# A change to a kernel

A Trainium2 kernel in Tile. Each change is traced through the code before it is run; then its result is given, and at the end why.

## The inputs

From the reference program:

~~~python
D_MODEL = 1024
BATCH = 1
SEQ = 1024
DEPTH = 2
N_MIXERS = 2
GRID_W = 64
EPS = 1e-6
ATT_HEADS = 8
ATT_KV_HEADS = 2
ATT_HEAD_DIM = 128
ATT_GROUP = ATT_HEADS // ATT_KV_HEADS
ATT_Q_BLOCK = 128
ROPE_THETA = 10000.0
ATT_Q_W = ATT_HEADS * ATT_HEAD_DIM
ATT_KV_W = ATT_KV_HEADS * ATT_HEAD_DIM
ATT_IN_W = 2 * ATT_Q_W + 2 * ATT_KV_W
GDN_QK_HEADS = 8
GDN_V_HEADS = 16
GDN_DK = 128
GDN_DV = 128
GDN_CONV = 5
GDN_CHUNK = 64
GDN_QK_W = GDN_QK_HEADS * GDN_DK
GDN_V_W = GDN_V_HEADS * GDN_DV
GDN_CONV_W = 2 * GDN_QK_W + GDN_V_W
GDN_IN_W = GDN_CONV_W + GDN_V_W + 4 * GDN_V_HEADS
D_FF = 2816
FFN_CONV = 3
kernel_name = "hybrid_axial_gqa_gated_deltanet_convffn_encoder"
_drawn_inputs = setup_inputs
def setup_inputs(seed: int = 0) -> dict:
    key = jax.random.key(seed)
    ks = jax.random.split(key, 24)
    n_attn = (DEPTH + N_MIXERS - 1) // N_MIXERS
    n_gdn = DEPTH // N_MIXERS
    f32 = jnp.float32
    def w(k, shape, fan_in):
        return jax.random.normal(k, shape, f32) * (fan_in ** -0.5)
    def gain(k, shape):
        return 1.0 + 0.02 * jax.random.normal(k, shape, f32)
    a_log = jnp.log(jax.random.uniform(ks[12], (n_gdn, 2, GDN_V_HEADS), f32, 1.0, 16.0))
    dt = jnp.exp(jax.random.uniform(ks[13], (n_gdn, 2, GDN_V_HEADS), f32,
                                    float(np.log(1e-3)), float(np.log(1e-1))))
    dt_bias = dt + jnp.log(-jnp.expm1(-dt))
    return {
        "x": jax.random.normal(ks[0], (BATCH, SEQ, D_MODEL), f32),
        "norm_mix": gain(ks[1], (DEPTH, D_MODEL)),
        "norm_ffn": gain(ks[2], (DEPTH, D_MODEL)),
        "norm_final": gain(ks[3], (D_MODEL,)),
        "attn_w_in": w(ks[4], (n_attn, D_MODEL, ATT_IN_W), D_MODEL),
        "attn_q_norm": gain(ks[5], (n_attn, ATT_HEAD_DIM)),
        "attn_k_norm": gain(ks[6], (n_attn, ATT_HEAD_DIM)),
        "attn_w_out": w(ks[7], (n_attn, ATT_Q_W, D_MODEL), ATT_Q_W),
        "gdn_w_in": w(ks[8], (n_gdn, D_MODEL, GDN_IN_W), D_MODEL),
        "gdn_conv_w": w(ks[9], (n_gdn, GDN_CONV, GDN_CONV_W), GDN_CONV),
        "gdn_conv_b": 0.02 * jax.random.normal(ks[10], (n_gdn, GDN_CONV_W), f32),
        "gdn_a_log": a_log,
        "gdn_dt_bias": dt_bias,
        "gdn_o_norm": gain(ks[14], (n_gdn, GDN_DV)),
        "gdn_w_out": w(ks[15], (n_gdn, GDN_V_W, D_MODEL), GDN_V_W),
        "ffn_w_up": w(ks[16], (DEPTH, D_MODEL, 2 * D_FF), D_MODEL),
        "ffn_conv_w": w(ks[17], (DEPTH, FFN_CONV, 2 * D_FF), FFN_CONV),
        "ffn_conv_b": 0.02 * jax.random.normal(ks[18], (DEPTH, 2 * D_FF), f32),
        "ffn_w_down": w(ks[19], (DEPTH, D_FF, D_MODEL), D_FF),
    }
def setup_inputs(seed=0):
    import zlib
    import numpy as np
    out = dict(_drawn_inputs(seed))
    spreads = {}
    factors = {'norm_mix': 3.372,
     'norm_final': 9.017,
     'attn_q_norm': 8.0,
     'attn_k_norm': 8.0,
     'gdn_conv_b': 3.17,
     'gdn_o_norm': 16.215,
     'norm_ffn': 4.991,
     'ffn_conv_b': 5.049}
    for name, (base, spread) in spreads.items():
        noise = np.random.default_rng([zlib.crc32(name.encode()), seed]).standard_normal(out[name].shape)
        drawn = base * np.exp(spread * noise) if base else spread * noise
        out[name] = __import__('jax').numpy.asarray(drawn.astype(out[name].dtype))
    for name, factor in factors.items():
        out[name] = (out[name] * factor).astype(out[name].dtype)
    return out
~~~

## The kernel

This version passes the check below. Parts that the changes do not touch are left out, as marked.

~~~python
# ... lines 1 to 4 stand in the diff
from concourse import mybir
from concourse.bass_utils import run_bass_kernel_spmd
F32 = mybir.dt.float32
F32R = mybir.dt.float32r
F16 = mybir.dt.float16
AF = mybir.ActivationFunctionType
ALU = mybir.AluOpType
AX = mybir.AxisListType
PSUM = bass.MemoryType.PSUM
DRAM = bass.MemoryType.DRAM
P = 128
S = 1024
D = 1024
KT = D // P
NC = S // P
NH = 8
EPS = 1e-6
NFF = 22
FF_GROUPS = (6, 6, 6, 4)
H2 = S // 2
HALVES = (slice(0, H2), slice(H2, S))
Q32 = [slice(32 * i, 32 * i + 32) for i in range(4)]
def flat(t):
    return t.rearrange("p a b -> p (a b)")
class Trunk:
    def __init__(self, ctx, tc, ap):
        self.tc, self.nc, self.ap = tc, tc.nc, ap
        nc = self.nc
        pool = lambda **k: ctx.enter_context(tc.tile_pool(**k))
# ... lines 34 to 40 stand in the diff
        self.power = self.const.tile([P, 16], F32, name="power")
        nc.vector.memset(self.power, -0.5)
        self.gain_mix = self.load("norm_mix", [P, 2, KT])
        self.gain_ffn = self.load("norm_ffn", [P, 2, KT])
        self.gain_final = self.load("norm_final", [P, KT])
    def load(self, name, shape, pool=None, src=None, bufs=None):
        t = (pool or self.const).tile(list(shape), F32, name=name, bufs=bufs)
        self.nc.sync.dma_start(out=t, in_=self.ap[name] if src is None else src)
        return t
    def big(self):
# ... lines 51 to 56 stand in the diff
            setattr(self, n, ctx.enter_context(self.tc.tile_pool(name=n, bufs=b, space=PSUM)))
        return ctx
    def spill(self, name, src, shape=(P, S)):
        t = self.dram.tile(list(shape), F32, name=name)
        self.nc.sync.dma_start(out=t, in_=src)
        return t
    def split(self, src, hi, lo):
        self.nc.scalar.copy(out=hi, in_=src)
        self.nc.vector.tensor_tensor(out=lo, in0=src, in1=hi.bitcast(F32), op=ALU.subtract)
    def weights(self, src):
        kt, n = src.shape[1], src.shape[2]
        step = H2 // n
        out = []
        for k in range(0, kt, step):
            c = min(step, kt - k)
            raw = self.wp.tile([P, H2], F32, name="w_raw", bufs=2)[:, :c * n]
            hi = self.wp.tile([P, H2], F32R, name="w_hi")[:, :c * n]
            lo = self.wp.tile([P, H2], F32R, name="w_lo")[:, :c * n]
            self.nc.sync.dma_start(out=raw, in_=src[:, k:k + c].rearrange("p k n -> p (k n)"))
            self.split(raw, hi, lo)
            out += [(hi[:, i * n:(i + 1) * n], lo[:, i * n:(i + 1) * n]) for i in range(c)]
        return out
    def dense(self, acc, w, ys, halves=HALVES):
        n = len(ys)
        one = len(halves) == 1
        for k, ((hi, lo), (yh, yl)) in enumerate(zip(w, ys)):
            for t, (a, y) in enumerate(((hi, yh), (hi, yl), (lo, yh))):
                for hs in halves:
                    self.nc.tensor.matmul(acc if one else acc[:, hs], lhsT=a, rhs=y[:, hs],
                                          start=(k == 0 and t == 0), stop=(k == n - 1 and t == 2))
    def pair(self, pool, tag="y", w=S):
        return (pool.tile([P, w], F32R, name=tag + "h"), pool.tile([P, w], F32R, name=tag + "l"))
    def rstd(self, tot, n, pool, tag="rs"):
        nc = self.nc
        w = tot.shape[-1]
        v, r = (pool.tile([P, w], F32, name=f"{tag}{i}_{w}", bufs=2) for i in range(2))
        nc.vector.tensor_scalar(out=v, in0=tot, scalar1=1.0 / n, scalar2=EPS, op0=ALU.mult, op1=ALU.add)
        nc.gpsimd.tensor_tensor(out=r, in0=v, in1=self.power[:, :w], op=ALU.pow)
        return r
    def lane_sums(self, acc, sq):
        for j in range(sq.shape[-1] // P):
            self.nc.tensor.matmul(acc[:, j:j + 1], lhsT=sq[:, j * P:(j + 1) * P], rhs=self.ones[:, 0:1],
                                  start=True, stop=True)
    def spread(self, r):
        bc = self.bank()
# ... lines 102 to 105 left out
    def norm(self, h, gain, tmp, ys=None, out=None):
        nc = self.nc
        for i, hs in enumerate(HALVES):
            ssq = None
            for k in range(KT):
                sq = tmp.tile([P, H2], F32, name="sq", bufs=3)
# ... lines 112 to 115 left out
            tot = self.bank()
            self.lane_sums(tot, ssq)
            bc = self.spread(self.rstd(tot[:, 0:H2 // P], D, tmp))
            for k in range(KT):
                y = tmp.tile([P, H2], F32, name="sq", bufs=3)
# ... lines 121 to 130 left out
        nc.scalar.copy(out=raw, in_=acc)
# ... lines 132 to 138 left out
    def attention(self):
        nc, tc, ap = self.nc, self.tc, self.ap
        w = ap["attn_in"]
        with ExitStack() as ctx, ExitStack() as kvs, self.banks(sp=4):
            kv = kvs.enter_context(tc.tile_pool(name="kv", bufs=1, side="right"))
            op = ctx.enter_context(tc.tile_pool(name="op", bufs=1))
            tmp = ctx.enter_context(tc.tile_pool(name="tmp", bufs=5))
            o = [op.tile([P, S], F32, name=f"o{h}") for h in range(NH)]
            gains = self.load("attn_gain", [P, 4], kv)
            ks = []
            vh = kv.tile([P, NC, 256], F32R, name="vh")
            vl = kv.tile([P, NC, 256], F32R, name="vl")
            scale = kv.tile([P, NH, NC], F32, name="scale")
            qd, gd = [], []
            with tc.tile_pool(name="yp", bufs=KT) as yp, tc.tile_pool(name="rp", bufs=1) as rp:
                for hs in HALVES:
                    for k in range(KT):
                        nc.sync.dma_start(out=o[k][:, hs], in_=ap["xT"][k][:, hs])
                self.cos = self.load("cos", [P, S], rp)
                self.sin = self.load("sin", [P, S], rp)
                ys = [self.pair(yp) for _ in range(KT)]
                self.norm(o, self.gain_mix[:, 0], tmp, ys)
                for j in range(2):
                    acc = self.big()
                    self.dense(acc, self.weights(w[NH + j]), ys)
                    sq = tmp.tile([P, S], F32, name="t")
                    r = self.rope(acc, gains[:, 2:3], gains[:, 3:4], sq, tmp)
                    kp = self.pair(kv, f"k{j}")
                    tot = self.bank()
                    self.lane_sums(tot, sq)
                    rk = self.rstd(tot[:, :NC], P, tmp)
                    for i, hs in enumerate(HALVES):
                        bc = self.spread(rk[:, 4 * i:4 * i + 4])
                        nc.vector.tensor_tensor(out=r[:, hs], in0=r[:, hs], in1=bc, op=ALU.mult)
                    self.split(r, *kp)
                    ks.append(kp)
                wv = self.weights(ap["attn_v"])
                for i in range(0, NC, 2):
                    acc = self.bank()
                    for t in range(2):
                        tok = slice((i + t) * P, (i + t + 1) * P)
                        for k, ((hi, lo), (yh, yl)) in enumerate(zip(wv, ys)):
                            for n, (a, b) in enumerate(((yh, hi), (yl, hi), (yh, lo))):
                                nc.tensor.matmul(acc[:, t * 256:(t + 1) * 256], lhsT=a[:, tok], rhs=b,
                                                 start=(k == 0 and n == 0), stop=(k == KT - 1 and n == 2))
# ... lines 184 to 190 left out
                for h in range(NH):
                    acc = self.big()
                    self.dense(acc, self.weights(w[h]), ys)
                    sq = tmp.tile([P, S], F32, name="t")
                    r = self.rope(acc, gains[:, 0:1], gains[:, 1:2], sq, tmp)
                    tot = self.bank()
# ... lines 197 to 200 left out
            with tc.tile_pool(name="qp", bufs=2) as qp, tc.tile_pool(name="pt", bufs=4) as ptp:
# ... lines 202 to 204 left out
            with tc.tile_pool(name="yp", bufs=KT) as yp:
                ys = [self.pair(yp) for _ in range(KT)]
# ... lines 207 to 211 left out
        for hs in HALVES:
# ... lines 213 to 215 left out
                r = tmp.tile([P, H2], F32, name="res", bufs=2)
                self.nc.sync.dma_start(out=r, in_=res(m)[:, hs])
                self.nc.vector.tensor_tensor(out=self.h[m][:, hs], in0=acc, in1=r, op=ALU.add)
    def heads(self, qd, gd, ks, vh, vl, scale, o, tmp, qp, ptp):
# ... lines 220 to 249 left out
        for g, (h, hs) in enumerate(groups):
# ... lines 251 to 256 left out
            for j in range(NC):
# ... lines 258 to 260 left out
                for i in range(4):
                    nc.tensor.transpose(out=pt[:, i * P:(i + 1) * P], in_=ps[g][i][:, j * P:(j + 1) * P],
                                        identity=self.ident)
# ... lines 264 to 269 left out
    def ffn_layer(self, layer):
        nc, tc, ap = self.nc, self.tc, self.ap
        with tc.tile_pool(name="yp", bufs=KT) as yp, tc.tile_pool(name="gp", bufs=6) as gp, \
                tc.tile_pool(name="tmp", bufs=5) as tmp, self.banks(sp=4):
            cw = self.load("ffn_cw", [P, 2 * NFF, 4], tmp, ap["ffn_cw"][layer], bufs=1)
            ys = [self.pair(yp) for _ in range(KT)]
            self.norm(self.h, self.gain_ffn[:, layer], tmp, ys)
            f0 = 0
            for gi, n in enumerate(FF_GROUPS):
# ... lines 279 to 302 left out
                else:
                    for hs in HALVES:
                        for m in range(KT):
                            acc = self.bank()
                            self.dense(acc, self.weights(w(m)), g, [hs])
                            nc.vector.tensor_tensor(out=self.h[m][:, hs], in0=acc, in1=self.h[m][:, hs], op=ALU.add)
                f0 += n
# ... lines 310 to 335 stand in the diff
            nc.scalar.activation(out=t[0], in_=t[0], func=AF.Exp, scale=-1.0)
            nc.vector.tensor_scalar(out=t[1], in0=t[0], scalar1=1.0, scalar2=None, op0=ALU.add)
            nc.scalar.activation(out=t[2], in_=t[1], func=AF.Ln)
            nc.vector.tensor_scalar(out=t[3], in0=t[1], scalar1=-1.0, scalar2=None, op0=ALU.add)
            nc.vector.tensor_tensor(out=t[0], in0=t[0], in1=t[3], op=ALU.subtract)
            nc.vector.reciprocal(out=t[1], in_=t[1])
            nc.vector.tensor_tensor(out=t[0], in0=t[0], in1=t[1], op=ALU.mult)
            nc.vector.tensor_tensor(out=t[0], in0=t[0], in1=t[2], op=ALU.add)
            sp = gt.tile([P, 2, 2, P], F32, name="sp")
            nc.vector.scalar_tensor_tensor(out=sp.rearrange("p a d m -> p (a d m)"), in0=xf, scalar=0.0, in1=t[0],
# ... lines 346 to 355 stand in the diff
                nc.tensor.matmul(tot[:, d * P:(d + 1) * P], lhsT=self.ones, rhs=g[:, d], start=True, stop=True)
            gc = gt.tile([P, 2, P], F32, name="gc")
            nc.vector.tensor_copy(out=flat(gc), in_=cum[:, :2 * P])
            self.egc, self.negc, self.ebias, self.egl, self.yds = (
                gp.tile([P, 2, P], F32, name=n) for n in ("egc", "negc", "ebias", "egl", "yds"))
# ... lines 361 to 364 left out
            nc.scalar.activation(out=flat(self.egl), in_=tot[:, :2 * P], func=AF.Exp)
            nc.vector.tensor_tensor(out=t[0][:, :2 * P], in0=tot[:, :2 * P], in1=flat(self.ebias), op=ALU.add)
            nc.scalar.activation(out=flat(self.yds), in_=t[0][:, :2 * P], func=AF.Exp)
            rows = self.bank()
            for d in range(2):
# ... lines 370 to 378 stand in the diff
        nc.scalar.activation(out=t, in_=acc, func=AF.Identity, scale=c[:, 2:3], bias=c[:, 5:6])
        for i, sh in ((0, -2), (1, -1), (3, 1), (4, 2)):
            o, a = (t[:, -sh:], acc[:, :S + sh]) if sh < 0 else (t[:, :S - sh], acc[:, sh:])
            nc.vector.scalar_tensor_tensor(out=o, in0=a, scalar=c[:, i:i + 1], in1=o, op0=ALU.mult, op1=ALU.add)
        nc.scalar.activation(out=t, in_=t, func=AF.Silu)
        return t
    def gdn_in(self, j, ys, tmp, dp):
        nc = self.nc
        w, cw = self.ap["gdn_in"], self.cw5
        pk = self.dram.tile([NC, P, 5, P], F32, name=f"pk{j}")
        self.pk.append(pk)
        def proj(i):
            acc = self.big()
            self.dense(acc, self.weights(w[i]), ys)
            return acc
# ... lines 394 to 444 stand in the diff
        return kks, qks
    def gate_rows(self, i, acc, tmp):
        z = tmp.tile([P, S], F32, name="t")
        self.nc.scalar.activation(out=z, in_=acc, func=AF.Silu)
# ... lines 449 to 481 stand in the diff
        self.negoff = self.load("negoff", [P, P], dp)
        self.lvl = self.load("lvl", [P, 2, 3, 32], dp)
        self.cw5 = self.load("gdn_cw", [P, 32, 6], dp)
        self.o_gain = self.load("gdn_gain", [P, 1], dp)
        half = {}
        for n, w in (("mask4", P), ("id32", 32), ("ident", P)):
            t = self.load(n, [P, w], dp) if n != "ident" else self.ident
# ... lines 489 to 499 stand in the diff
        every = lambda t: t.unsqueeze(1).broadcast_to([P, 16, t.shape[-1]])
        mms = lambda acc, l, r: [nc.tensor.matmul(acc[:, m], lhsT=l[:, m], rhs=r[:, m], start=True, stop=True)
                                 for m in range(16)]
        def plus(acc, l, r, base):
            for m in range(16):
# ... lines 505 to 524 stand in the diff
            acc = packed()
            plus(acc, bx, tp, id_all)
            tp = small("tp")
            nc.scalar.copy(out=flat(tp), in_=flat(acc))
        for lv in range(3):
# ... lines 530 to 539 left out
            tp = small("tp")
            nc.scalar.copy(out=flat(tp), in_=flat(acc))
        wk = dp.tile([P, 16, 32], F16, name="wk", bufs=1)
        nc.vector.transpose(out=flat(wk), in_=flat(tp))
        for q in Q32:
# ... lines 545 to 555 stand in the diff
        x64 = dp.tile([P, 16, 64], F16, name="x64", bufs=1)
        for h in range(2):
            ms = range(8 * h, 8 * h + 8)
# ... lines 559 to 565 stand in the diff
                nc.tensor.matmul(acc[b, m % 8], lhsT=w0[b, m, b], rhs=x64[b, m], start=True, stop=True)
# ... lines 567 to 668 stand in the diff
            yp = yps.enter_context(tc.tile_pool(name="yp", bufs=KT))
            ys = [self.pair(yp) for _ in range(KT)]
            xd = [self.spill(f"xd{k}", self.h[k]) for k in range(KT)]
            with tc.tile_pool(name="nt", bufs=1) as nt:
                self.norm(self.h, self.gain_mix[:, 1], nt, ys)
            self.hp.close()
            gp = right.enter_context(tc.tile_pool(name="gp", bufs=1, side="right"))
            self.gates(ys, gp)
# ... lines 677 to 697 stand in the diff
                for m in range(KT):
                    acc = self.big()
                    self.dense(acc, self.weights(ap["gdn_out"][m][:, k0:k1]), os)
                    r = tmp.tile([P, S], F32, name="t")
                    nc.sync.dma_start(out=r, in_=xd[m])
# ... lines 703 to 709 left out
            with tc.tile_pool(name="ot", bufs=2) as ot, self.banks(sp=4):
# ... lines 711 to 723 left out
    def run(self, out, start, stop):
# ... lines 725 to 732 left out
        if stop == 5:
            with tc.tile_pool(name="ft", bufs=1) as ft, self.banks(sp=4):
# ... lines 735 to 766 left out
    a["gdn_in"] = tiles(w[:, :48 * P], KT)
# ... lines 768 to 784 left out
    row, col = r[:, None] % 32, np.arange(32)[None, :]
# ... lines 786 to 797 left out
    col = np.tile(np.arange(64), 16).astype(f)
# ... lines 799 to 817 left out
~~~

## The check

Each version is built for the chip and then run in the instruction-level simulator with its race detector on. The run must end, and the outputs must be finite and agree with the reference within bounds. A version can fail by a data race, a semaphore race, a deadlock, NaN or inf, wrong values, a read of memory that it has not written, or a refusal by the build. The simulator fills memory that was never written with NaN and refuses most reads of bytes that still belong to an earlier tile. Tile gives a tile its slot at its first write; tiles of one tag take their slots in the order in which the code first writes them, while other ready work may be reordered; a deadlock over slots is found when the kernel is built. The race detector takes semaphore waits and drains, with what follows from them, as order. Queue order serves between TensorE's matmuls and transposes, except in the row-tile case below; on another engine it does not order a compute instruction's write after an earlier compute instruction's read, whatever the distance. It also counts as data races, when nothing orders them, two engines on one PSUM bank and 32-partition quadrant, reads included; two matmuls from different row tiles of one tiling mode into one bank and quadrant; and two Pool instructions in which different Q7 cores both read or both write the same 16 partitions, the cores being counted from each operand's start partition. A wait on an engine's compute instruction covers its earlier compute instructions. Most reads of SBUF or PSUM bytes last written under another tensor's name are refused, padding included.

## Change 1, to the kernel above

~~~diff
--- before.py
+++ after.py
@@ -1,4 +1,4 @@
-from contextlib import ExitStack
+from contextlib import ExitStack, contextmanager
 import numpy as np
 import concourse.bass as bass
 import concourse.tile as tile
@@ -34,7 +34,7 @@
         self.const = pool(name="const", bufs=1)
         self.dram = pool(name="dram", bufs=1, space=DRAM)
         self.mm = pool(name="mm", bufs=2, space=PSUM)
-        self.wp = pool(name="wp", bufs=4)
+        self.wp = pool(name="wp", bufs=3)
         self.ones = self.const.tile([P, P], F32, name="ones")
         nc.vector.memset(self.ones, 1.0)
         self.ident = self.load("ident", [P, P])
@@ -51,6 +51,13 @@
         return self.mm.tile([P, S], F32, name="mm")
     def bank(self):
         return self.sp.tile([P, H2], F32, name="sp")
+    @contextmanager
+    def ahead(self, n):
+        tc = self.tc
+        p = tc.cur_priority
+        q = tc.cur_priority = p - n * 100000
+        yield
+        tc.cur_priority = p + tc.cur_priority - q
     def banks(self, **bufs):
         ctx = ExitStack()
         for n, b in bufs.items():
@@ -310,26 +317,26 @@
     def gates(self, ys, gp):
         nc, tc, ap = self.nc, self.tc, self.ap
         with tc.tile_pool(name="gt", bufs=1) as gt:
+            rows = gt.tile([64, S], F32, name="rows")
+            acc = self.big()[:64]
+            self.dense(acc, self.weights(ap["gdn_ab"]), ys)
+            nc.scalar.copy(out=rows, in_=acc)
             acc = self.bank()
-            wab = self.weights(ap["gdn_ab"])
             for n in range(NC):
-                tok = slice(n * P, (n + 1) * P)
-                for k, ((hi, lo), (yh, yl)) in enumerate(zip(wab, ys)):
-                    for t, (a, b) in enumerate(((yh, hi), (yl, hi), (yh, lo))):
-                        nc.tensor.matmul(acc[:, n * 64:(n + 1) * 64], lhsT=a[:, tok], rhs=b,
-                                         start=(k == 0 and t == 0), stop=(k == KT - 1 and t == 2))
-            ab = acc.rearrange("p (n d a h) -> p n d a h", n=NC, d=2, a=2)
+                nc.tensor.transpose(out=acc[:, n * 64:(n + 1) * 64], in_=rows[:, n * P:(n + 1) * P],
+                                    identity=self.ident[:64, :64])
+            ab = acc.rearrange("p (n d a j v) -> p d a j n v", n=NC, d=2, a=2, v=2)
+            heads = lambda t: t.rearrange("p (j n v) -> p j n v", j=8, n=NC)
+            every = lambda t: t.rearrange("p (j v) -> p j v", v=2).unsqueeze(2).broadcast_to([P, 8, NC, 2])
             dtb = self.load("dtb", [P, 2, 16], gt, ap["gdn_dt"].partition_broadcast(P))
             alog = self.load("alog", [P, 2, 16], gt, ap["gdn_alog"].partition_broadcast(P))
             tri = self.load("tri", [P, 2, P], gt)
             nc.scalar.activation(out=alog, in_=alog, func=AF.Exp)
+            nc.vector.tensor_scalar(out=flat(alog), in0=flat(alog), scalar1=-1.0, scalar2=None, op0=ALU.mult)
             x = gt.tile([P, 2, 2, P], F32, name="x")
             for d in range(2):
-                xa = x[:, 0, d].rearrange("p (n h) -> p n h", n=NC)
-                xb = x[:, 1, d].rearrange("p (n h) -> p n h", n=NC)
-                nc.vector.tensor_tensor(out=xa, in0=ab[:, :, d, 0], op=ALU.add,
-                                        in1=dtb[:, d].unsqueeze(1).broadcast_to([P, NC, 16]))
-                nc.vector.tensor_scalar(out=xb, in0=ab[:, :, d, 1], scalar1=-1.0, scalar2=None, op0=ALU.mult)
+                nc.vector.tensor_tensor(out=heads(x[:, 0, d]), in0=ab[:, d, 0], in1=every(dtb[:, d]), op=ALU.add)
+                nc.vector.tensor_scalar(out=heads(x[:, 1, d]), in0=ab[:, d, 1], scalar1=-1.0, scalar2=None, op0=ALU.mult)
             xf = x.rearrange("p a d m -> p (a d m)")
             t = [gt.tile([P, 512], F32, name=f"sp{i}") for i in range(4)]
             nc.vector.scalar_tensor_tensor(out=t[0], in0=xf, scalar=-1.0, in1=xf, op0=ALU.mult, op1=ALU.max)
@@ -346,10 +353,7 @@
                                            op0=ALU.max, op1=ALU.add)
             g = gt.tile([P, 2, P], F32, name="g")
             for d in range(2):
-                nc.vector.scalar_tensor_tensor(
-                    out=g[:, d].rearrange("p (n h) -> p n h", n=NC), scalar=-1.0, op0=ALU.mult, op1=ALU.mult,
-                    in0=sp[:, 0, d].rearrange("p (n h) -> p n h", n=NC),
-                    in1=alog[:, d].unsqueeze(1).broadcast_to([P, NC, 16]))
+                nc.vector.tensor_tensor(out=heads(g[:, d]), in0=heads(sp[:, 0, d]), in1=every(alog[:, d]), op=ALU.mult)
             cum, tot = self.bank(), self.bank()
             for d in range(2):
                 nc.tensor.matmul(cum[:, d * P:(d + 1) * P], lhsT=tri[:, d], rhs=g[:, d], start=True, stop=True)
@@ -370,9 +374,9 @@
                 nc.tensor.transpose(out=rows[:, d * P:(d + 1) * P], in_=gc[:, d], identity=self.ident)
             rs = gt.tile([P, 2, P], F32, name="rs")
             nc.scalar.copy(out=flat(rs), in_=rows[:, :2 * P])
-            self.grow = self.dram.tile([2, 16, NC, P], F32, name="grow")
+            self.grow = self.dram.tile([2, P, P], F32, name="grow")
             for d in range(2):
-                nc.sync.dma_start(out=self.grow[d].rearrange("h n c -> n h c"), in_=rs[:, d])
+                nc.sync.dma_start(out=self.grow[d], in_=rs[:, d])
     def conv5(self, acc, c, tmp):
         nc = self.nc
         t = tmp.tile([P, S], F32, name="t")
@@ -394,51 +398,55 @@
         def put(i, t):
             nc.sync.dma_start(out=pk[:, :, i].rearrange("n p c -> p n c"), in_=t.rearrange("p (n c) -> p n c", n=NC))
         def natural(t, i):
-            pt = self.big()
-            for n in range(NC):
-                nc.tensor.transpose(out=pt[:, n * P:(n + 1) * P], in_=t[:, n * P:(n + 1) * P], identity=self.ident)
-            r = tmp.tile([P, S], F32, name="t")
-            nc.scalar.copy(out=r, in_=pt)
-            put(i, r)
-        kq = []
-        tot = self.bank()
-        for i, c in enumerate((8 + j, j)):
-            t = self.conv5(proj(c), cw[:, c], tmp)
-            sq = tmp.tile([P, S], F32, name="t")
-            nc.scalar.activation(out=sq, in_=t, func=AF.Square)
-            self.lane_sums(tot[:, i * NC:(i + 1) * NC], sq)
-            kq.append(t)
+            for h in range(2):
+                pt = self.bank()
+                for n in range(4):
+                    nc.tensor.transpose(out=pt[:, n * P:(n + 1) * P], in_=t[:, h * H2 + n * P:h * H2 + (n + 1) * P],
+                                        identity=self.ident)
+                r = tmp.tile([P, H2], F32, name="h", bufs=2)
+                nc.scalar.copy(out=r, in_=pt)
+                nc.sync.dma_start(out=pk[4 * h:4 * h + 4, :, i].rearrange("n p c -> p n c"),
+                                  in_=r.rearrange("p (n c) -> p n c", n=4))
+        kq = [self.conv5(proj(c), cw[:, c], tmp) for c in (8 + j, j)]
+        with self.ahead(2):
+            tot = self.bank()
+            for i in range(2):
+                for h, hs in enumerate(HALVES):
+                    sq = tmp.tile([P, H2], F32, name="h", bufs=2)
+                    nc.scalar.activation(out=sq, in_=kq[i][:, hs], func=AF.Square)
+                    self.lane_sums(tot[:, i * NC + 4 * h:i * NC + 4 * h + 4], sq)
+            r = self.rstd(tot[:, :2 * NC], 1, dp)
+            self.rq.append(dp.tile([P, NC, 2], F32, name="rq", bufs=2))
+            nc.vector.tensor_scalar(out=self.rq[j], in0=r[:, NC:].unsqueeze(2).broadcast_to([P, NC, 2]),
+                                    scalar1=float(P) ** -0.5, scalar2=None, op0=ALU.mult)
+            kT, qT = kq
+            rd = self.dram.tile([NC, P], F32, name=f"rd{j}")
+            nc.sync.dma_start(out=rd.rearrange("n p -> p n"), in_=r[:, :NC])
+            for h, hs in enumerate(HALVES):
+                bc = tmp.tile([P, H2], F32, name="h", bufs=2)
+                nc.sync.dma_start(out=bc.rearrange("p (n c) -> p n c", n=4),
+                                  in_=rd[4 * h:4 * h + 4].partition_broadcast(P))
+                nc.vector.tensor_tensor(out=kT[:, hs], in0=kT[:, hs], in1=bc, op=ALU.mult)
+            put(0, kT)
+            put(1, qT)
+            kks, qks = {}, {}
+            for i in (1, 0):
+                kks[i], qks[i] = (dp.tile([P, H2], F32, name=n, bufs=3) for n in ("kks", "qks"))
+                for rhs, dst in ((kT, kks[i]), (qT, qks[i])):
+                    acc = self.bank()
+                    for n in range(4):
+                        tok = slice((4 * i + n) * P, (4 * i + n + 1) * P)
+                        nc.tensor.matmul(acc[:, n * P:(n + 1) * P], lhsT=kT[:, tok], rhs=rhs[:, tok], start=True, stop=True)
+                    if rhs is kT:
+                        chunks = lambda t: t.rearrange("p (n c) -> p n c", n=4)
+                        nc.vector.tensor_tensor(out=chunks(dst), in0=chunks(acc), op=ALU.mult,
+                                                in1=self.negoff.unsqueeze(1).broadcast_to([P, 4, P]))
+                    else:
+                        nc.scalar.copy(out=dst, in_=acc)
         z = lambda e: self.gate_rows(2 * j + e, proj(32 + 2 * j + e), tmp)
         z(0)
-        r = self.rstd(tot[:, :2 * NC], 1, dp)
-        nc.vector.tensor_scalar(out=r[:, NC:], in0=r[:, NC:], scalar1=float(P) ** -0.5, scalar2=None, op0=ALU.mult)
-        pt = self.bank()
-        nc.tensor.transpose(out=pt[:2 * NC, :P], in_=r, identity=self.ident)
-        rr = dp.tile([2 * NC, P], F32, name="rr", bufs=1)
-        nc.vector.tensor_copy(out=rr, in_=pt[:2 * NC, :P])
-        rd = self.spill(f"rd{j}", rr, (2 * NC, P))
-        for i, t in enumerate(kq):
-            bc = tmp.tile([P, S], F32, name="t")
-            nc.sync.dma_start(out=bc.rearrange("p (n c) -> p n c", n=NC),
-                              in_=rd[i * NC:(i + 1) * NC].partition_broadcast(P))
-            nc.vector.tensor_tensor(out=t, in0=t, in1=bc, op=ALU.mult)
-            put(i, t)
-        kT, qT = kq
-        kks = dp.tile([P, S], F32, name="kks", bufs=1)
-        qks = dp.tile([P, S], F32, name="qks", bufs=1)
-        for rhs, dst in ((kT, kks), (qT, qks)):
-            acc = self.big()
-            for n in range(NC):
-                tok = slice(n * P, (n + 1) * P)
-                nc.tensor.matmul(acc[:, tok], lhsT=kT[:, tok], rhs=rhs[:, tok], start=True, stop=True)
-            if dst is kks:
-                nc.vector.tensor_tensor(out=kks.rearrange("p (n c) -> p n c", n=NC), op=ALU.mult,
-                                        in0=acc.rearrange("p (n c) -> p n c", n=NC),
-                                        in1=self.negoff.unsqueeze(1).broadcast_to([P, NC, P]))
-            else:
-                nc.scalar.copy(out=qks, in_=acc)
+        z(1)
         natural(kT, 2)
-        z(1)
         for e in range(2):
             i = 16 + 2 * j + e
             natural(self.conv5(proj(i), cw[:, i], tmp), 3 + e)
@@ -449,33 +457,30 @@
         self.zd[i] = self.spill(f"zd{i}", z)
     def decay(self, j, d, kks, qks, dp):
         nc = self.nc
-        ah = dp.tile([P, 16, P], F16, name="ah", bufs=1)
-        al = dp.tile([P, 16, P], F16, name="al", bufs=1)
-        prs = []
-        for hf in range(2):
-            pr = dp.tile([P, 8, P], F32, name="pr", bufs=3)
+        ah, al, prs = {}, {}, {}
+        for i in (range(4) if d == 0 else range(3, -1, -1)):
+            if i // 2 not in ah:
+                ah[i // 2], al[i // 2] = (dp.tile([P, 8, P], F16, name=n, bufs=3) for n in ("ah", "al"))
+            pr = prs[i] = dp.tile([P, 4, P], F32, name="pr", bufs=6)
+            m0 = 16 * j + 4 * i
+            nc.sync.dma_start(out=pr, in_=self.grow[d, m0:m0 + 4].partition_broadcast(P))
+            for m in range(4):
+                nc.vector.scalar_tensor_tensor(out=pr[:, m], in0=pr[:, m], in1=self.maskneg[:, d],
+                                               scalar=self.ebias[:, d, m0 + m:m0 + m + 1], op0=ALU.add, op1=ALU.add)
+            nc.scalar.activation(out=pr, in_=pr, func=AF.Exp)
             prn = pr.rearrange("p (n v) c -> p n v c", v=2)
-            for v in range(2):
-                nc.sync.dma_start(out=prn[:, :, v], in_=self.grow[d, 2 * j + v, 4 * hf:4 * hf + 4].partition_broadcast(P))
-            for n in range(4):
-                for v in range(2):
-                    m = (4 * hf + n) * 16 + 2 * j + v
-                    nc.vector.scalar_tensor_tensor(out=prn[:, n, v], in0=prn[:, n, v], in1=self.maskneg[:, d],
-                                                   scalar=self.ebias[:, d, m:m + 1], op0=ALU.add, op1=ALU.add)
-            nc.scalar.activation(out=flat(pr), in_=flat(pr), func=AF.Exp)
-            bc = lambda t: (t[:, hf * H2:(hf + 1) * H2].rearrange("p (n c) -> p n c", n=4).unsqueeze(2)
-                            .broadcast_to([P, 4, 2, P]))
-            at = dp.tile([P, 8, P], F32, name="at", bufs=1)
+            bc = lambda t: (t[i // 2][:, (i % 2) * 256:(i % 2) * 256 + 256].rearrange("p (n c) -> p n c", n=2)
+                            .unsqueeze(2).broadcast_to([P, 2, 2, P]))
+            at = dp.tile([P, 4, P], F32, name="at", bufs=1)
             nc.vector.tensor_tensor(out=at.rearrange("p (n v) c -> p n v c", v=2), in0=prn, in1=bc(kks), op=ALU.mult)
             nc.vector.tensor_tensor(out=prn, in0=prn, in1=bc(qks), op=ALU.mult)
-            hs = slice(8 * hf, 8 * hf + 8)
-            nc.scalar.copy(out=ah[:, hs], in_=at)
-            nc.vector.tensor_tensor(out=al[:, hs], in0=at, in1=ah[:, hs], op=ALU.subtract)
-            prs.append(pr)
+            hi, lo = (t[i // 2][:, 4 * (i % 2):4 * (i % 2) + 4] for t in (ah, al))
+            nc.scalar.copy(out=hi, in_=at)
+            nc.vector.tensor_tensor(out=lo, in0=at, in1=hi, op=ALU.subtract)
         return ah, al, prs
     def delta_buffers(self, dp):
         nc = self.nc
-        self.zb = {n: dp.tile([P, 16, P], F16, name=n, bufs=1) for n in ("ax", "bx", "ap", "t0", "w0")}
+        self.zb = {n: dp.tile([P, 16, P], F16, name=n, bufs=1) for n in ("ax", "bx", "t0", "w0")}
         for n in self.zb:
             nc.vector.memset(self.zb[n], 0.0)
         self.maskneg = self.load("maskneg", [P, 2, P], dp)
@@ -489,11 +494,12 @@
             half[n] = dp.tile([P, w], F16, name=n + "_16", bufs=1)
             nc.vector.tensor_copy(out=half[n], in_=t)
         self.mask4, self.id32, self.ident16 = half["mask4"], half["id32"], half["ident"]
-        self.nident16 = dp.tile([P, P], F16, name="nident16", bufs=1)
-        nc.vector.tensor_scalar(out=self.nident16, in0=self.ident, scalar1=-1.0, scalar2=None, op0=ALU.mult)
+        self.nident16, self.twice16 = (dp.tile([P, P], F16, name=n, bufs=1) for n in ("nident16", "twice16"))
+        for t, f in ((self.nident16, -1.0), (self.twice16, 2.0)):
+            nc.vector.tensor_scalar(out=t, in0=self.ident, scalar1=f, scalar2=None, op0=ALU.mult)
     def inverse(self, d, ah, al, dp):
         nc = self.nc
-        ax, bx, apb, t0, w0 = (self.zb[n] for n in ("ax", "bx", "ap", "t0", "w0"))
+        ax, bx, t0, w0 = (self.zb[n] for n in ("ax", "bx", "t0", "w0"))
         up = [(Q32[i], Q32[i + 1]) for i in (0, 2)]
         dn = [(Q32[i + 1], Q32[i]) for i in (0, 2)]
         a, b = (slice(0, 64), slice(64, 128)) if d == 0 else (slice(64, 128), slice(0, 64))
@@ -505,20 +511,18 @@
                 nc.tensor.matmul(acc[:, m], lhsT=l[:, m], rhs=r[:, m], start=(m == 0), stop=False)
             nc.tensor.matmul(flat(acc), lhsT=self.ident16, rhs=base, start=False, stop=True)
         packed = lambda: self.ip.tile([P, 16, 32], F32, name="ip")
-        small = lambda n: dp.tile([P, 16, 32], F16, name=n, bufs=2)
-        for r, c in (dn if d == 0 else up):
-            nc.gpsimd.memset(apb[r, :, c], 0.0)
+        small = lambda n: dp.tile([P, 16, 32], F16, name=n, bufs=2 if n == "tp" else 1)
         for r, c in (up if d == 0 else dn):
             nc.gpsimd.memset(t0[r, :, c], 0.0)
         for r, c in (dn if d == 0 else up) + (up if d == 0 else dn):
             nc.gpsimd.memset(w0[r, :, c], 0.0)
         nc.gpsimd.memset(t0[a, :, b], 0.0)
         nc.gpsimd.memset(w0[b, :, a], 0.0)
-        for q in Q32:
-            nc.vector.tensor_copy(out=ax[q, :, q], in_=ah[q, :, q])
-        for s, c in (up if d == 0 else dn):
-            nc.vector.tensor_copy(out=apb[s, :, c], in_=ah[s, :, c])
-        nc.vector.tensor_tensor(out=bx, in0=ah, in1=every(self.mask4), op=ALU.mult)
+        for h in ah:
+            hs = slice(8 * h, 8 * h + 8)
+            for q in Q32:
+                nc.vector.tensor_copy(out=ax[q, hs, q], in_=ah[h][q, :, q])
+            nc.vector.tensor_tensor(out=bx[:, hs], in0=ah[h], in1=every(self.mask4)[:, hs], op=ALU.mult)
         id_all = every(self.id32)
         tp = id_all
         for k in range(3):
@@ -545,11 +549,16 @@
             nc.vector.tensor_copy(out=w0[q, :, q], in_=wk[q])
             nc.vector.tensor_copy(out=t0[q, :, q], in_=tp[q])
         acc = packed()
-        mms(acc, apb, tp)
         x = small("x")
-        nc.scalar.copy(out=flat(x), in_=flat(acc))
+        for c, r in (dn if d == 0 else up):
+            for m in range(16):
+                nc.tensor.matmul(acc[c, m], lhsT=ah[m // 8][r, m % 8, c], rhs=tp[r, m], start=True, stop=True)
+        for c, r in (dn if d == 0 else up):
+            nc.scalar.copy(out=x[c], in_=acc[c])
         acc = packed()
-        mms(acc, w0, x)
+        for c, r in (dn if d == 0 else up):
+            for m in range(16):
+                nc.tensor.matmul(acc[c, m], lhsT=w0[c, m, c], rhs=x[c, m], start=True, stop=True)
         for r, c in (dn if d == 0 else up):
             nc.scalar.copy(out=t0[r, :, c], in_=acc[r])
             nc.vector.transpose(out=w0[c, :, r], in_=t0[r, :, c])
@@ -559,7 +568,7 @@
             hs = slice(8 * h, 8 * h + 8)
             acc = self.ip.tile([P, 8, 64], F32, name="ip")
             for m in ms:
-                nc.tensor.matmul(acc[b, m % 8], lhsT=ah[a, m, b], rhs=t0[a, m, a], start=True, stop=True)
+                nc.tensor.matmul(acc[b, m % 8], lhsT=ah[h][a, m % 8, b], rhs=t0[a, m, a], start=True, stop=True)
             nc.scalar.copy(out=x64[b, hs], in_=acc[b])
             acc = self.ip.tile([P, 8, 64], F32, name="ip")
             for m in ms:
@@ -567,102 +576,110 @@
                 nc.tensor.matmul(acc[a, m % 8], lhsT=x64[b, m], rhs=w0[b, m, b], start=True, stop=True)
             nc.scalar.copy(out=t0[b, hs, a], in_=acc[b])
             nc.scalar.copy(out=w0[a, hs, b], in_=acc[a])
-        ws = [dp.tile([P, 8, P], F32, name="w", bufs=3) for _ in range(2)]
+        ws = {}
         for h in (range(4) if d == 0 else range(3, -1, -1)):
             ms = range(4 * h, 4 * h + 4)
             hs = slice(4 * h, 4 * h + 4)
             acc = self.ip.tile([P, 4, P], F32, name="ip")
             for m in ms:
-                nc.tensor.matmul(acc[:, m % 4], lhsT=ah[:, m], rhs=t0[:, m], start=(m % 4 == 0), stop=False)
-                nc.tensor.matmul(acc[:, m % 4], lhsT=al[:, m], rhs=t0[:, m], start=False, stop=False)
-            nc.tensor.matmul(flat(acc), lhsT=self.nident16, rhs=flat(t0[:, hs]), start=False, stop=False)
-            nc.tensor.matmul(flat(acc), lhsT=self.ident16, start=False, stop=True,
-                             rhs=self.ident16.unsqueeze(1).broadcast_to([P, 4, P]))
+                nc.tensor.matmul(acc[:, m % 4], lhsT=ah[h // 2][:, m % 8], rhs=t0[:, m], start=(m % 4 == 0), stop=False)
+                nc.tensor.matmul(acc[:, m % 4], lhsT=al[h // 2][:, m % 8], rhs=t0[:, m], start=False, stop=False)
+            nc.tensor.matmul(flat(acc), lhsT=self.nident16, rhs=flat(t0[:, hs]), start=False, stop=True)
             r = dp.tile([P, 4, P], F16, name="r", bufs=2)
             nc.scalar.copy(out=r, in_=acc)
             acc = self.ip.tile([P, 4, P], F32, name="ip")
             for m in ms:
                 nc.tensor.matmul(acc[:, m % 4], lhsT=r[:, m % 4], rhs=w0[:, m], start=(m % 4 == 0), stop=False)
-            nc.tensor.matmul(flat(acc), lhsT=self.ident16, rhs=flat(w0[:, hs]), start=False, stop=True)
-            nc.scalar.copy(out=ws[h // 2][:, 4 * (h % 2):4 * (h % 2) + 4], in_=acc)
+            nc.tensor.matmul(flat(acc), lhsT=self.twice16, rhs=flat(w0[:, hs]), start=False, stop=True)
+            ws[h] = dp.tile([P, 4, P], F32, name="w", bufs=6)
+            nc.scalar.copy(out=ws[h], in_=acc)
         return ws
     def chain(self, j, d, ws, prs, o, dp):
         nc = self.nc
-        st = dp.tile([P, 2, P], F32, name="st", bufs=2)
-        sf = flat(st)
+        st = dp.tile([P, 2, P], F32, name="st", bufs=1)
+        sd = dp.tile([P, 2, P], F32, name="sd", bufs=1)
         for t in range(NC):
             n = t if d == 0 else NC - 1 - t
-            hf, i = n // 4, 2 * (n % 4)
-            w, pr = ws[hf], prs[hf]
-            col = lambda tile_, e: tile_[:, d, n * 16 + 2 * j + e: n * 16 + 2 * j + e + 1]
+            q, i, m = n // 2, 2 * (n % 2), 16 * j + 2 * n
+            on = o[n // 4][:, n % 4]
+            w, pr = ws[q], prs[q]
+            col = lambda tile_, e: tile_[:, d, m + e: m + e + 1]
             c = dp.tile([P, 5, P], F32, name="c", bufs=2)
             nc.sync.dma_start(out=c, in_=self.pk[j][n])
             kT, qT, kn, v = c[:, 0], c[:, 1], c[:, 2], c[:, 3:5]
+            if t < NC - 1:
+                kd = dp.tile([P, 2, P], F32, name="kd", bufs=1)
+                for e in range(2):
+                    nc.gpsimd.tensor_scalar(out=kd[:, e], in0=kn, scalar1=col(self.yds, e), scalar2=1.0,
+                                            op0=ALU.mult, op1=ALU.mult)
+                    if t:
+                        nc.gpsimd.tensor_scalar(out=sd[:, e], in0=st[:, e], scalar1=col(self.egl, e), scalar2=1.0,
+                                                op0=ALU.mult, op1=ALU.mult)
             if t:
                 a = self.cp.tile([P, 2, 2, P], F32, name="cp")
-                nc.tensor.matmul(a[:, 0], lhsT=kT, rhs=sf, start=True, stop=True)
-                nc.tensor.matmul(a[:, 1], lhsT=qT, rhs=sf, start=True, stop=True)
-                r = dp.tile([P, 2, P], F32, name="r0", bufs=2)
+                nc.tensor.matmul(a[:, 0], lhsT=kT, rhs=flat(st), start=True, stop=True)
+                nc.tensor.matmul(a[:, 1], lhsT=qT, rhs=flat(st), start=True, stop=True)
+                r = dp.tile([P, 2, P], F32, name="r0", bufs=1)
                 for e in range(2):
                     nc.vector.scalar_tensor_tensor(out=r[:, e], in0=a[:, 0, e], scalar=col(self.negc, e), in1=v[:, e],
                                                    op0=ALU.mult, op1=ALU.add)
                 for e in range(2):
                     if d == 0:
-                        nc.scalar.activation(out=o[:, n, e], in_=a[:, 1, e], func=AF.Identity, scale=col(self.egc, e))
+                        nc.scalar.activation(out=on[:, e], in_=a[:, 1, e], func=AF.Identity, scale=col(self.egc, e))
                     else:
-                        nc.vector.scalar_tensor_tensor(out=o[:, n, e], in0=a[:, 1, e], scalar=col(self.egc, e),
-                                                       in1=o[:, n, e], op0=ALU.mult, op1=ALU.add)
+                        nc.vector.scalar_tensor_tensor(out=on[:, e], in0=a[:, 1, e], scalar=col(self.egc, e),
+                                                       in1=on[:, e], op0=ALU.mult, op1=ALU.add)
             else:
                 r = v
             b = self.cp.tile([P, 2, 2, P], F32, name="cp")
             for e in range(2):
                 nc.tensor.matmul(b[:, 0, e], lhsT=w[:, i + e], rhs=r[:, e], start=True, stop=True)
-            y = dp.tile([P, 2, P], F32, name="y", bufs=2)
+            y = dp.tile([P, 2, P], F32, name="y", bufs=1)
             nc.scalar.copy(out=y, in_=b[:, 0])
             if t < NC - 1:
-                yd = dp.tile([P, 2, P], F32, name="yd", bufs=2)
+                cc = self.cp.tile([P, 2, P], F32, name="cp")
                 for e in range(2):
-                    nc.vector.tensor_scalar(out=yd[:, e], in0=b[:, 0, e], scalar1=col(self.yds, e), scalar2=None,
-                                            op0=ALU.mult)
-                cc = self.cp.tile([P, 2, P], F32, name="cp")
-                nc.tensor.matmul(cc, lhsT=kn, rhs=yd, start=True, stop=True)
+                    nc.tensor.matmul(cc[:, e], lhsT=kd[:, e], rhs=y[:, e], start=True, stop=True)
                 if t == 0:
                     nc.scalar.copy(out=st, in_=cc)
                 else:
-                    for e in range(2):
-                        nc.vector.scalar_tensor_tensor(out=st[:, e], in0=st[:, e], scalar=col(self.egl, e),
-                                                       in1=cc[:, e], op0=ALU.mult, op1=ALU.add)
+                    nc.vector.tensor_tensor(out=st, in0=cc, in1=sd, op=ALU.add)
             for e in range(2):
                 nc.tensor.matmul(b[:, 1, e], lhsT=pr[:, i + e], rhs=y[:, e], start=True, stop=True)
             if t == 0 and d == 0:
-                nc.scalar.copy(out=o[:, n], in_=b[:, 1])
+                nc.scalar.copy(out=on, in_=b[:, 1])
             else:
-                nc.vector.tensor_tensor(out=o[:, n], in0=b[:, 1], in1=o[:, n], op=ALU.add)
+                nc.vector.tensor_tensor(out=on, in0=b[:, 1], in1=on, op=ALU.add)
     def head_out(self, j, o, dp):
         nc = self.nc
-        of = o.rearrange("p n e c -> p (n e) c")
-        ss = dp.tile([P, 16], F32, name="ss", bufs=1)
-        for h in range(4):
-            sq = dp.tile([P, 4, P], F32, name="ho", bufs=1)
-            hs = slice(4 * h, 4 * h + 4)
-            nc.scalar.activation(out=sq, in_=of[:, hs], func=AF.Square)
-            nc.vector.tensor_reduce(out=ss[:, hs], in_=sq, op=ALU.add, axis=AX.X)
-        rs = self.rstd(ss, P, dp, tag="ro")
-        nc.vector.tensor_tensor(out=of, in0=of, in1=rs.unsqueeze(2).broadcast_to([P, 16, P]), op=ALU.mult)
-        for e in range(2):
-            od = self.dram.tile([P, S], F32, name=f"od{2 * j + e}")
-            for i, hs in enumerate(HALVES):
-                z = dp.tile([P, H2], F32, name="ho", bufs=1)
+        od = [self.dram.tile([P, S], F32, name=f"od{2 * j + e}") for e in range(2)]
+        for i in (1, 0):
+            hs = HALVES[i]
+            ss = dp.tile([P, 8], F32, name="ss", bufs=1)
+            of = o[i].rearrange("p n e c -> p (n e) c")
+            for m in range(8):
+                sq = dp.tile([P, P], F32, name="sq", bufs=1)
+                nc.scalar.activation(out=sq, in_=of[:, m], func=AF.Square, accum_out=ss[:, m:m + 1])
+            rq = self.rq[j][:, 4 * i:4 * i + 4].rearrange("p n e -> p (n e)")
+            for _ in range(2):
+                nc.vector.tensor_tensor(out=ss, in0=ss, in1=rq, op=ALU.mult)
+            rs = self.rstd(ss, P, dp, tag="ro")
+            nc.vector.tensor_tensor(out=rs, in0=rs, in1=rq, op=ALU.mult)
+            for m in range(8):
+                nc.gpsimd.tensor_scalar(out=of[:, m], in0=of[:, m], scalar1=rs[:, m:m + 1], scalar2=1.0,
+                                        op0=ALU.mult, op1=ALU.mult)
+            for e in range(2):
+                z = dp.tile([P, H2], F32, name="z", bufs=1)
                 nc.sync.dma_start(out=z, in_=self.zd[2 * j + e][:, hs])
-                pt = self.cp.tile([P, H2], F32, name="cp")
+                pt = self.bank()
                 for n in range(4):
-                    nc.tensor.transpose(out=pt[:, n * P:(n + 1) * P], in_=o[:, 4 * i + n, e], identity=self.ident)
+                    nc.tensor.transpose(out=pt[:, n * P:(n + 1) * P], in_=o[i][:, n, e], identity=self.ident)
                 nc.vector.scalar_tensor_tensor(out=z, in0=pt, scalar=self.o_gain, in1=z, op0=ALU.mult, op1=ALU.mult)
-                nc.sync.dma_start(out=od[:, hs], in_=z)
-            self.od.append(od)
+                nc.sync.dma_start(out=od[e][:, hs], in_=z)
+        self.od += od
     def gdn(self):
         nc, tc, ap = self.nc, self.tc, self.ap
-        self.pk, self.zd, self.od = [], {}, []
+        self.pk, self.rq, self.zd, self.od = [], [], {}, []
         with ExitStack() as left, ExitStack() as right:
             nb = left.enter_context(self.banks(sp=4))
             yps = left.enter_context(ExitStack())
@@ -677,21 +694,24 @@
             nb.close()
             nb = left.enter_context(self.banks(sp=1, ip=1, cp=2))
             dp = right.enter_context(tc.tile_pool(name="dp", bufs=1, side="right"))
-            tmp = right.enter_context(tc.tile_pool(name="tmp", bufs=4, side="right"))
+            tmp = right.enter_context(tc.tile_pool(name="tmp", bufs=3, side="right"))
             self.delta_buffers(dp)
-            grams = self.gdn_in(0, ys, tmp, dp)
+            tc.cur_priority += 1000000
+            grams = {0: self.gdn_in(0, ys, tmp, dp)}
             for j in range(8):
-                o = dp.tile([P, NC, 2, P], F32, name="o", bufs=1)
-                for d in range(2):
-                    ah, al, prs = self.decay(j, d, *grams, dp)
-                    ws = self.inverse(d, ah, al, dp)
-                    self.chain(j, d, ws, prs, o, dp)
-                self.head_out(j, o, dp)
                 if j < 7:
-                    grams = self.gdn_in(j + 1, ys, tmp, dp)
+                    grams[j + 1] = self.gdn_in(j + 1, ys, tmp, dp)
                 if j == 6:
                     yps.close()
                     oy = left.enter_context(tc.tile_pool(name="oy", bufs=KT))
+                o = [dp.tile([P, 4, 2, P], F32, name="o", bufs=3) for _ in range(2)]
+                for d in range(2):
+                    with self.ahead(4):
+                        ah, al, prs = self.decay(j, d, *grams[j], dp)
+                        ws = self.inverse(d, ah, al, dp)
+                    with self.ahead(2):
+                        self.chain(j, d, ws, prs, o, dp)
+                self.head_out(j, o, dp)
             for i, (k0, k1) in enumerate(((0, 8), (8, 14))):
                 os = self.split_rows(self.od[k0:k1], oy, tmp)
                 nxt = []
~~~

### Trace

1. The diff, hunk by hunk.
 - Import: adds `contextmanager`.
 - `wp`: `bufs=4` becomes `bufs=3`. `w_hi` and `w_lo` in `weights` name no `bufs` of their own, so both follow it; `w_raw` keeps 2.
 - `ahead`: shifts `tc.cur_priority` and restores it with the advance kept.
 - `gates`: projects to `rows` [64, 1024], transposes into one bank, and moves the heads to (j, n, v) order. `alog` is negated once; `grow` becomes [2, P, P].
 - `gdn_in`: half-width tiles on tag `h` (2), `rq` (2), `kks`/`qks` (3), and `rd` in DRAM.
 - `decay`: `ah`/`al` halves (3), `pr` quarters (6), `at` of 4.
 - `delta_buffers`/`inverse`: drops `ap`; adds `twice16`, 32-row matmuls, and `w` quarters (6).
 - `chain`: `st`, `sd`, `kd`, `r0`, `y` have one buffer each; Pool does the scaling.
 - `head_out`: `rq` scaling, and banks from `sp`.
 - `gdn`: `gdn_in(j + 1)` is written before `decay(j)`; `o` has 3 buffers, `tmp` 3.

2. `wp`, callers with 128 columns. In `weights`, `step = H2 // n` = 512 // 128 = 4, so eight k blocks make two `w_hi` and two `w_lo` tiles. `dense` has k outermost, so the first tile is finished after k = 3. Three slots hold such a projection plus half of the next. The `gdn_ab` weights have 64 columns (the output is 64 partitions): step 8, one tile. These callers are served.

3. `wp`, the value projection. Is there a caller that holds more than three tiles at once? `wv = self.weights(ap["attn_v"])` is written before its loop. The loop writes `acc[:, t * 256:(t + 1) * 256]` with `rhs=b`, so n = 256 and step = 512 // 256 = 2. `stop=(k == KT - 1 and n == 2)` needs k up to 7, so kt = 8. The list is built over k = 0, 2, 4, 6: four `w_hi` tiles and four `w_lo` tiles. The old four slots were exactly enough; three are one short.

4. Who frees the first of those tiles? Call them H0 (k 0,1), H1 (2,3), H2 (4,5), H3 (6,7). H3's first write is `nc.scalar.copy(out=hi, in_=src)` in `split`, and needs the release of H0, H1 or H2. A release depends on all accessors of the tile. The loop is tokens outside, k inside:
 - First trip, i = 0, t = 0: k = 0..5 read H0 to H2, then k = 6, 7 read H3.
 - Middle trip, i = 2, t = 0: k = 0 reads H0 again.
 - Last trip, i = 6, t = 1: k = 0, 1 are H0's last readers; k = 4, 5 are H2's.
 So no slot is free until the matmuls of i = 6, t = 1 at k = 0, 1 have run.

5. Can reordering run those readers before H3 exists? Four `sp` banks exist here (`self.banks(sp=4)`), so the i = 2, 4 and 6 accumulators could each start their t = 0 group. Within one accumulator, however, t = 0 and t = 1 share a 2 KiB bank. The group for t = 0 stays open until k = 7, which needs H3. The t = 1 group begins with `start=True`. Per the Trainium skill's PSUM page, such a matmul clears the written bits of the whole bank over its quadrants. Moved ahead of t = 0's k = 6, it would make that matmul overwrite the partial sum. Keeping TensorE's queue order within the bank forbids the move. Then i = 6, t = 1, k = 0 waits for i = 6, t = 0, k = 7, which waits for H3, which waits for H0, which waits for i = 6, t = 1, k = 0. The cycle closes. `w_lo` has the same one, through `(yh, lo)`. Were the move allowed after all, the outcome on a chip would be wrong sums.

6. Does omitted text loosen this? Lines 184 to 190 follow the loop's matmul and cannot shorten H0's life inside it. The cut through `attn_v` is fixed by the 256-column outputs and by `KT`.

7. `kks` with 3 slots. `gdn_in(0)` and `gdn_in(1)` write four tiles before `decay(0)` in the code. The fourth needs j = 0's half 1, last read in `decay(0, 1)` at i = 3, 2. That part needs a third `ah`/`al` pair and the fifth and sixth `pr`, all available, and nothing from `gdn_in(1)`. The scheduler can take it first, so this place is not a forced cycle.

8. `inverse`, row tiles. For d = 0 the new matmuls write quadrant 1 from row tile 0 and quadrant 3 from row tile 2: one bank, different quadrants. The next group writes quadrant 1 from row tile 1 into the single `ip` slot, after `nc.scalar.copy(out=x[c], in_=acc[c])` has read the first result. Only written quadrants of `x` are read. This closes.

9. `chain` and operands. Pool's `tensor_scalar` touches `kd`, `sd`, `st` and `of`, all SBUF. `sd` is written whenever 0 < t < 7, and is read at those same trips by `in1=sd`. The `cc` halves are disjoint columns and each is a single matmul. `2·w0 + r.T·w0`, with r now lacking the identity, equals the old expression with it. No unwritten read appears.

10. `grow`: row m = 16j + 2n + v of the transposed `gc` is written per d, and `m0 = 16 * j + 4 * i` reads four such rows, matching `ebias` columns and `col`. The renumbering is consistent.

11. Weighing: the certain fault is the three-slot `wp` against four simultaneously live `w_hi` and `w_lo` tiles in `attention`, which is reached before any of the delta-layer changes matter. The scheduler is expected to find no slot for H3 while building. A reordered TensorE stream is the less likely alternative; the other places examined close. The forecast is a slot deadlock.

Verdict before the run: it deadlocks (chance of passing: 8 in 100).

### Result

The version deadlocked.

~~~text
DeadlockException: Deadlock detected!
Tile res_4665 (needed by I-4666, InstDMACopy from kernel.py::224) is waiting for a slot of tag 'res' (without tag= or offset=, a tile's tag is its name) of pool 'tmp' (bufs=2); all of that tag's slots are held by res_4585, res_4625.
Tile w_hi_506 (needed by I-509, InstTensorCopy from kernel.py::71) is waiting for a slot of tag 'w_hi' (without tag= or offset=, a tile's tag is its name) of pool 'wp' (bufs=3); all of that tag's slots are held by w_hi_488, w_hi_494, w_hi_500.
Tile w_raw_722 (needed by I-725, InstDMACopy from kernel.py::82) is waiting for a slot of tag 'w_raw' (without tag= or offset=, a tile's tag is its name) of pool 'wp' (bufs=2); all of that tag's slots are held by w_raw_505, w_raw_716.
If the tiles on a line above must be live at the same time, raise bufs= for their tag or give some of them another tag.
  line 834, in kernel: build(nc, arrs)
  line 828, in build: with tile.TileContext(nc) as tc, ExitStack() as ctx:
~~~

## Trying a fix

Steps 3 and 4 found this: `w_hi_506` is H3, written at line 71 in `split`; the held `w_hi_488`, `w_hi_494` and `w_hi_500` are H0 to H2. A repair must supply a fourth pair outside the three-slot `wp`, only while `attention` needs it.

~~~diff
--- before.py
+++ after.py
@@ -71,5 +71,5 @@
         self.nc.scalar.copy(out=hi, in_=src)
         self.nc.vector.tensor_tensor(out=lo, in0=src, in1=hi.bitcast(F32), op=ALU.subtract)
-    def weights(self, src):
+    def weights(self, src, pool=None):
         kt, n = src.shape[1], src.shape[2]
         step = H2 // n
@@ -78,6 +78,6 @@
             c = min(step, kt - k)
             raw = self.wp.tile([P, H2], F32, name="w_raw", bufs=2)[:, :c * n]
-            hi = self.wp.tile([P, H2], F32R, name="w_hi")[:, :c * n]
-            lo = self.wp.tile([P, H2], F32R, name="w_lo")[:, :c * n]
+            hi = (pool or self.wp).tile([P, H2], F32R, name="w_hi")[:, :c * n]
+            lo = (pool or self.wp).tile([P, H2], F32R, name="w_lo")[:, :c * n]
             self.nc.sync.dma_start(out=raw, in_=src[:, k:k + c].rearrange("p k n -> p (k n)"))
             self.split(raw, hi, lo)
@@ -180,5 +180,5 @@
                     self.split(r, *kp)
                     ks.append(kp)
-                wv = self.weights(ap["attn_v"])
+                wv = self.weights(ap["attn_v"][:, :6]) + self.weights(ap["attn_v"][:, 6:], rp)
                 for i in range(0, NC, 2):
                     acc = self.bank()
~~~

k = 0 to 5 fill the three `wp` slots; k = 6 and 7 take one `w_hi` and one `w_lo` in `rp`, so the value loop waits for no slot. The pair adds 4 KiB per partition there, just what `bufs=3` freed, and `wp` stays small for the delta layer. The remaining risk is a second fault in that rewritten layer: the single `sp` bank, the three `kks` slots, the SBUF total or a race. Chance of passing: 70 in 100.

The patched version passed the check.

The run confirms that the build finds slots and that the check passes; the patched version was not run on a chip. The patch cures the fault for the check and keeps the change; it gives back 4 KiB per partition in `attention`. Two wordings go too far. "A repair must supply a fourth pair outside the three-slot `wp`": another slot in `wp` was not tried. "waits for no slot": `acc = self.bank()` still takes an `sp` slot.

## Why change 1 failed

The deciding rule, that a tile waits at its first write until a slot of its tag is released, comes from the check's text and the message; the count comes from the code. In the passing kernel `bufs=4` protected these lines: it held exactly the tiles that the 256-column value weights need at once.

On a chip. The build stops while the instructions are being ordered, so no program exists and nothing reaches a chip.

The trace in hindsight. The forecast was right. Steps 3 and 4 decided it, and step 5 adds the order within a bank that closes the cycle.

Step 7's doubt, three slots for `kks` against `gdn_in` running one head ahead, is settled as to the build: the patched version keeps that code and passed. The results of steps 8 to 10 are likewise borne out by that pass, for this check. Step 6 rested on left-out lines only to say that they cannot shorten the life of the first tile inside the loop.

To carry over. When a pool's `bufs` is lowered, count for every caller of that tag how many tiles are live at once, from the shapes passed. A caller with wider operands, whose loop rereads all of its tiles, can need more slots than the rest.
